# A change to a kernel

A Trainium2 kernel in raw Bass. Each change is traced through the code before it is run; then its result is given, and at the end why.

## The inputs

From the reference program:

~~~python
D_MODEL = 1024
BATCH = 1
SEQ = 256
DEPTH = 2
HEAD_DIM = 64
GRID_W = 64
Q_BLOCK = 128
EPS = 1e-6
NEG_BIG = -1e30
F_MIN = 1e-6
A_HEADS = 6
A_KV_HEADS = 2
ROPE_THETA = 10000.0
B_HEADS = 4
B_KEY_DIM = 64
B_CHUNK = 64
C_HEADS = 6
C_KV_HEADS = 2
C_BRANCHES = ((128, 1), (512, 4), (2048, 16))
D_FF = 2816
CONV_W = 3
A_W = A_HEADS * HEAD_DIM
B_W = B_HEADS * HEAD_DIM
B_K = B_HEADS * B_KEY_DIM
C_W = C_HEADS * HEAD_DIM
MIX_W = A_W + B_W + C_W
SPLITS = (A_W, A_KV_HEADS * HEAD_DIM, A_KV_HEADS * HEAD_DIM,
          B_K, B_K, B_K, B_W, B_W,
          C_W, C_KV_HEADS * HEAD_DIM, C_KV_HEADS * HEAD_DIM)
IN_W = sum(SPLITS)
CONV_CH = 512
CONV_K = 3
FOX_HEADS = 8
FOX_WIDTH = FOX_HEADS * HEAD_DIM
EVEN_IN = 3 * CONV_CH + 3 * FOX_WIDTH + FOX_HEADS
NSA_GROUPS = 4
NSA_HPG = 4
NSA_HEADS = NSA_GROUPS * NSA_HPG
NSA_WIDTH = NSA_HEADS * HEAD_DIM
NSA_KV = NSA_GROUPS * HEAD_DIM
CMP_LEN = 32
CMP_STRIDE = 16
SLC_LEN = 64
SLC_TOPN = 16
WINDOW = 512
SLC_QCHUNK = 16
def setup_inputs(seed=0):
    out = dict(first_inputs(seed))
    for name, value in second_inputs(seed + 1).items():
        if name != "x":
            out[name + "_2"] = value
    return out
def setup_inputs(seed=0):
    import zlib
    import numpy as np
    out = dict(_drawn_inputs(seed))
    spreads = {}
    factors = {'norm_g': 4.089,
     'a_q_norm': 8.0,
     'a_k_norm': 8.0,
     'b_out_norm': 8.0,
     'c_q_norm': 8.0,
     'c_k_norm': 8.0,
     'conv_b': 5.767,
     'ada_b_2': 5.015,
     'norm_g_2': 2.739,
     'even_q_g_2': 56.248,
     'even_k_g_2': 56.525,
     'odd_b_gate_2': 64.0,
     'odd_q_g_2': 47.817,
     'odd_k_g_2': 43.206,
     'odd_cmp_pos_2': 50.295,
     'rel_table_2': 26.28,
     'even_b_f_2': 30.912,
     'odd_cmp_w1_2': 3.312,
     'odd_cmp_w2_2': 2.738,
     'peer_w_q_2': 3.102,
     'peer_keys_2': 3.149,
     'peer_u_2': 3.807,
     'peer_v_2': 3.122}
    for name, (base, spread) in spreads.items():
        noise = np.random.default_rng([zlib.crc32(name.encode()), seed]).standard_normal(out[name].shape)
        drawn = base * np.exp(spread * noise) if base else spread * noise
        out[name] = jnp.asarray(drawn.astype(out[name].dtype))
    for name, factor in factors.items():
        out[name] = (out[name] * factor).astype(out[name].dtype)
    return out
~~~

## The kernel

This version passes the check below. Parts that the changes do not touch are left out, as marked.

~~~python
import math
from contextlib import ExitStack
import numpy as np
import concourse.bass as bass
from concourse import mybir
F32 = mybir.dt.float32
U32 = mybir.dt.uint32
ALU = mybir.AluOpType
ACT = mybir.ActivationFunctionType
AX = mybir.AxisListType
P = 128
D = 1024
T = 256
HD = 64
DC = D // P
TT = T // P
DEPTH = 2
# ... lines 18 to 20 left out
FF = 2816
FC = FF // P
GRID_W = 64
# ... lines 24 to 30 stand in the diff
PH, NK, TOPK = 8, 128, 16
U_IN, U_OUT, U_UP, U_DOWN = 22, DC, 2 * FC, FC
U_LAYER = U_IN + U_OUT + U_UP + U_DOWN
U_FOX = 25 + DC
U_NSA = 21 + 8 + DC
U_PQ = DC
B_FOX = DEPTH * U_LAYER
B_PEER = (B_FOX + U_FOX + U_PQ, B_FOX + U_FOX + U_PQ + 2 * NK + U_NSA + U_PQ)
B_NSA = B_PEER[0] + 2 * NK
NG = NK // RING
def columns():
    at, n = {}, 0
# ... lines 43 to 53 left out
        at[name] = n
# ... lines 55 to 63 left out
N_CONST = _n
# ... lines 65 to 131 left out
def lay_out(x):
    A = np.asarray
# ... lines 134 to 136 left out
    xT = g["x"][0].T.reshape(DC, P, T).transpose(1, 0, 2)
# ... lines 138 to 182 left out
    for l in range(DEPTH):
        w = g["w_in"][l]
        cut = np.split(w, np.cumsum([384, 128, 128, 256, 256, 256, 256, 256, 384, 128]), 1)
# ... lines 186 to 193 left out
        rows = g["w_out"][l].reshape(16, HD, D)
# ... lines 195 to 227 left out
    rows = g["odd_w_out_2"][0].reshape(16, HD, D)
# ... lines 229 to 245 left out
def build(nc, io, out):
    ctx = ExitStack()
    with ctx:
        sb = lambda name, shape, dt=F32: ctx.enter_context(nc.sbuf_tensor(name, shape, dt))
        sems = {}
        def sem(name):
            if name not in sems:
                sems[name] = ctx.enter_context(nc.semaphore(name))
            return sems[name]
        ring = sb("ring", [P, RING, DC, P])
        xT = sb("xT", [P, DC, T])
        hT = sb("hT", [P, DC, T])
        consts = sb("consts", [P, N_CONST])
        params = sb("params", [P, N_COL])
        mod = sb("mod", [P, 2 * DEPTH, 6, DC])
        gscale = sb("gscale", [P, 2 * DEPTH, 2, DC])
        std = sb("std", [P, T])
        rstd = sb("rstd", [P, T])
        epsc = sb("epsc", [P, 1])
        sums = sb("sums", [P, 4, 2])
# ... lines 266 to 271 stand in the diff
            n = int(np.prod(shape))
            v = arena[:, top[0]:top[0] + n]
            top[0] += n
            assert top[0] <= 128 * T, top[0]
            if len(shape) == 1:
                return v
            names = "abcde"[:len(shape)]
            return v.rearrange(f"p ({' '.join(names)}) -> p {' '.join(names)}", **dict(zip(names[1:], shape[1:])))
        const = lambda name: consts[:, CONST[name][0]:CONST[name][1]]
        ident, ones, blk, rot = const("ident"), const("ones"), const("blk"), const("rot")
        cos, sin, iota, half, lvl = const("cos"), const("sin"), const("iota"), const("half"), const("lvl")
        sel8 = const("sel8").rearrange("p (h m) -> p h m", h=8)
        cmask = const("cmask").rearrange("p (t n) -> p t n", t=TT)
        def col(name, l=None, k=0, n=1):
# ... lines 286 to 292 stand in the diff
        lmask = mixc[:, N_ALIBI:N_ALIBI + N_LM].rearrange("p (l t) -> p l t", l=7)
        causal = mixc[:, N_ALIBI + N_LM:]
        common = top[0]
        mixT = place(DC, T)
        sq = place(DC, T)
        levels = top[0]
        dl = place(2, 4, T)
        eq, ek = place(2, 4, T), place(2, 4, T)
        after_levels, top[0] = top[0], levels
# ... lines 302 to 307 left out
        top[0] = after_levels
        mixers = top[0]
# ... lines 310 to 321 left out
        first_end = top[0]
        top[0] = mixers
# ... lines 324 to 329 stand in the diff
        rsF = place(8, T)
        kzF = place(4, 2, T)
        vF = place(4, TT, 2, P)
        cum, lsig, fzero = place(T), place(T), place(T)
        top[0] = mixers
# ... lines 335 to 340 left out
        top[0] = 0
# ... lines 342 to 351 left out
        gates = place(TT, 48)
# ... lines 353 to 356 left out
        acts_g = arena[:, :].rearrange("p (g k t) -> p g k t", k=RING, t=T)
        top[0] = NK // 2 * T
# ... lines 359 to 370 left out
        chosen = place(TT, 3, PH, TOPK)
        gsum = place(TT, PH)
        chT = sb("chT", [P, 3, T])
        keysb = sb("keysb", [P, 2 * NK])
# ... lines 375 to 381 stand in the diff
        PTb = lambda u: lev[1][:, 512 * (u % 2):512 * (u % 2) + 512].rearrange("p (h c q) -> p h c q", h=2, c=2)
        job = {}
        NATT = 12
# ... lines 385 to 387 left out
        for l in range(DEPTH):
            plan(("norm", 2 * l), 1)
            plan(("in", l), U_IN // 2)
# ... lines 391 to 431 left out
        def units_of(l):
            us = []
            for q, kz, v, al, o in ((rawA, kzA, vA, None, 0), (rawC, kzC, vC, alibi, 5)):
                for p in range(3):
                    for t in range(TT):
                        b = None if al is None else al[:, p::3, window(t)]
                        us.append(Unit(q[:, p, t * P:(t + 1) * P], kz, v, b, mixT[:, o + p, t * P:(t + 1) * P]))
            return us
# ... lines 440 to 444 left out
        def nsa_units():
            us = []
            for c in range(8):
                g2, j = c // 4, c % 4
                for t in range(TT):
                    for br in range(2):
                        at = (8 * g2 + j) * 3 + 1 + br
                        us.append(Unit(rawQ[:, c, t * P:(t + 1) * P], kzN[:, br, g2], vN[:, br, g2],
                                       bias[:, 2 * c:2 * c + 2, :] if t else bias[:, 2 * c:2 * c + 2, P:T],
                                       mixT[:, c, t * P:(t + 1) * P], gate=gates[:, t, at:at + 13:12],
                                       pre=(Vc[:, g2, j], pcT[:, t, g2]) if br == 0 else None,
                                       first=br == 0, last=br == 1))
            return us
# ... lines 458 to 463 stand in the diff
            def seq(ins, signal=chain, value=None):
                if value is None:
                    n[signal] = n.get(signal, 0) + 1
                    ins.then_inc(sem(signal), 1)
                    eng.wait_ge(sem(signal), n[signal])
                else:
                    ins.then_inc(signal, 1)
                    eng.wait_ge(signal, value)
# ... lines 472 to 489 stand in the diff
                    sp.wait_ge(sem("units_used"), u - RING + 1)
# ... lines 491 to 507 stand in the diff
                    groups = src[p].rearrange("(g k) p n -> g k p n", k=RING)
                    with sp.Fori(0, NG) as g:
                        for k in range(RING):
                            sp.wait_ge(sem("units_used"), g * RING + (base + k - RING + 1))
                            sp.dma_start(ring[:, (base + k) % RING].rearrange("p (o c) n -> p o (c n)", o=1),
                                         groups[bass.ds(g, 1), k].rearrange("o p n -> p o n"))\
                                .then_inc(sem(f"unit_in{(base + k) % RING}"), 16)
            sp.dma_start(keysb[:, :], io["small"][:, 2 * P:4 * P]).then_inc(sem("keys_in"), 16)
            sp.dma_start(w2bd[:, :, :].rearrange("p a m -> p (a m)"), io["small"][:, 0:2 * P]).then_inc(sem("w2_in"), 16)
            for k in range(U_FOX + U_PQ):
                load_unit(io["stream_fox"][k], B_FOX + k)
            load_experts(0)
            for k in range(U_NSA + U_PQ):
                load_unit(io["stream_nsa"][k], B_NSA + k)
                if k == 0:
                    sp.wait_ge(sem("sums_y"), 1)
                    sp.dma_start(relc, io["rel"]).then_inc(sem("rel_in"), 16)
                    sp.dma_start(keysb[:, :], io["small"][:, 4 * P:6 * P]).then_inc(sem("keys_in"), 16)
            load_experts(1)
            sp.wait_ge(sem("x_ready"), 8)
            sp.dma_start(out, xT[:, :, :]).then_inc(sem("out_written"), 16)
            sp.wait_ge(sem("out_written"), 16)
        @ex.tensor
        def _(pe):
            state = {"unit": -1, "pending": False}
            def mm(o, lhsT, rhs, start=True, stop=True, signal=None, **kw):
                ins = nc.tensor.matmul(o, lhsT, rhs, start=start, stop=stop, **kw)
                if signal is not None:
                    ins.then_inc(signal, 1)
                elif state["pending"]:
                    ins.then_inc(sem("units_used"), 1)
                    state["pending"] = False
            def next_unit():
# ... lines 541 to 544 left out
                pe.wait_ge(sem(f"unit_in{u % RING}"), 16 * (u // RING + 1))
# ... lines 546 to 574 left out
            def level(l, k):
# ... lines 576 to 578 left out
                if l > 0 and k < 2:
                    pe.wait_ge(sem("pt_ready"), l * NATT)
# ... lines 581 to 591 left out
            def attention(name, us, u0):
# ... lines 593 to 632 left out
            pe.wait_ge(sem("consts_in"), 16)
            for l in range(DEPTH):
# ... lines 635 to 670 left out
                pe.wait_ge(*freed("att", l, NATT - 1))
                pe.wait_ge(*freed("att", l, NATT - 2))
# ... lines 673 to 682 left out
                for k in range(4):
                    b = open_job("down", l, k)
                    for j in range(2):
                        for c in range(FC):
                            at = (2 * k + j) * FC + c
                            if at % 8 == 0:
                                w = next_unit()
                            if k == 0 and j == 0:
                                pe.wait_ge(sem("z_ready"), l * FC + c + 1)
                            mm(b[:, j * T:(j + 1) * T], w[:, at % 8], zT[:, c], c == 0, c == FC - 1,
                               filled("down", l, k)[0] if j and c == FC - 1 else None)
            def scores_of_keys(p):
                pe.wait_ge(sem("keys_in"), 16 * (p + 1))
                for k in range(4):
                    b = open_job("pq", p, k)
                    tile_T(b, 0, hT, None, first=k == 0, h0=8 * (5 + 2 * p))
                    tile_T(b, 1, hT, filled("pq", p, k)[0])
# ... lines 700 to 706 left out
                        mm(b[:, j * T:(j + 1) * T], qP[:, h, (k // 4) * P:(k // 4 + 1) * P], keysb[:, :],
                           signal=filled("ps", p, k)[0] if j else None)
            def experts(p):
# ... lines 710 to 719 stand in the diff
                            for c in range(DC):
                                ins = nc.tensor.matmul(banks[k // 2][:, (k % 2) * T:(k % 2 + 1) * T],
                                                       ring[:, u % RING, c], hT[:, c], start=c == 0, stop=c == DC - 1)
                                if c == 0:
# ... lines 724 to 762 stand in the diff
                state["pending"] = False
            def mm_(o, lhsT, rhs, signal=None):
                ins = nc.tensor.matmul(o, lhsT, rhs, start=True, stop=True)
                if signal is not None:
                    ins.then_inc(signal, 1)
# ... lines 768 to 882 left out
        def _(act):
            seq = counter(act, "act_chain")
            A = nc.scalar.activation
            def wait(*sv):
                act.wait_ge(*sv)
            def norm(o):
                if o:
                    wait(sem("x_ready"), o)
                A(sq, xT[:, :, :], ACT.Square).then_inc(sem("sq_ready"), 1)
# ... lines 892 to 895 left out
                for c in range(DC):
                    wait(sem("h_scaled"), 8 * o + c + 1)
                    A(hT[:, c], hT[:, c], ACT.Identity, bias=mod[:, l, 3 * w, c:c + 1]).then_inc(sem("h_ready"), 1)
            def drain(dst, *j):
                wait(*filled(*j))
                A(dst, bank_of(*j)[:, :], ACT.Copy).then_inc(freed(*j)[0], 1)
            def roots(dst, name, l, n):
                for i in range(n):
                    wait(*filled(name, l, i))
                    A(dst[:, 2 * i:2 * i + 2], bank_of(name, l, i)[:, :].rearrange("p (a t) -> p a t", a=2), ACT.Sqrt,
                      bias=epsc[:, :], scale=1.0 / HD).then_inc(freed(name, l, i)[0], 1)
# ... lines 907 to 919 left out
            def attention(name, us, u0):
                n, jobs = len(us), 0
                ends = []
                mids = 0
                for un in us:
                    if un.last:
                        ends.append(filled(*name, jobs))
                        jobs += 1
                    else:
                        mids += 1
                        ends.append((sem("pv_mid"), mids))
                for step in range(n + 2):
                    if step < n:
                        u, nk = u0 + step, keys_of(us[step])
                        wait(sem("max_ready"), u + 1)
                        if u >= 3:
                            wait(sem("pt_filled"), u - 2)
                        for hh in range(2):
                            A(pr[:, u % 3, hh, 0:nk], sc[:, u % 2, hh, 0:nk], ACT.Exp, bias=nmax[:, u % 4, hh:hh + 1],
                              accum_out=sums[:, u % 4, hh:hh + 1]).then_inc(sem("exp_ready"), 1)
                    if 0 <= step - 2 < n:
                        u = u0 + step - 2
                        nc_ = keys_of(us[step - 2]) // P
                        wait(sem("pt_filled"), u + 1)
                        if step - 2 >= 2:
                            wait(*ends[step - 4])
                        A(pt[:, u % 2, :, 0:nc_], PTb(u)[:, :, 0:nc_], ACT.Copy).then_inc(sem("pt_ready"), 1)
            def experts(p):
# ... lines 948 to 955 left out
                if p == 0:
                    act.sem_inc(sem("act_freed"), 4)
                def gelu(g0, g1):
                    with act.Fori(g0, g1) as g:
                        for k in range(4):
# ... lines 961 to 970 stand in the diff
                        .then_inc(sem("chosen_T"), 1)
# ... lines 972 to 985 stand in the diff
                wait(sem("f_ready"), l + 1)
                A(C2, fk, ACT.Ln).then_inc(sem("logf"), 1)
                drain(qB[:, 0:2], "in", l, 2)
                drain(qB[:, 2:4], "in", l, 3)
                for k in range(4, 11):
                    if k < 6:
                        drain(rawA[:, 2 * (k - 4):2 * (k - 4) + 2], "in", l, k)
                    elif k < 8:
                        drain(rawC[:, 2 * (k - 6):2 * (k - 6) + 2], "in", l, k)
                    elif k == 8:
                        wait(*filled("in", l, k))
                        b = bank_of("in", l, k)
                        for i, v in enumerate((vA, vC)):
                            for hh in range(2):
                                src = b[:, i * T:(i + 1) * T].rearrange("p (t c) -> p t c", t=TT)[:, :, hh * HD:(hh + 1) * HD]
                                ins = A(v[:, :, hh, hh * HD:(hh + 1) * HD], src, ACT.Copy)
                                last = i == 1 and hh == 1
                                ins.then_inc(freed("in", l, k)[0] if last else sem("act_free"), 1)
                    elif k == 9:
                        wait(*filled("in", l, k))
                        b = bank_of("in", l, k)
                        for i in range(2):
                            for hh in range(2):
                                src = b[:, i * T:(i + 1) * T].rearrange("p (t c) -> p t c", t=TT)[:, :, hh * HD:(hh + 1) * HD]
                                ins = A(vB[:, :, 2 * i + hh, hh * HD:(hh + 1) * HD], src, ACT.Copy)
                                last = i == 1 and hh == 1
                                ins.then_inc(freed("in", l, k)[0] if last else sem("vz_ready") if i == 1 and hh == 0 else sem("act_free"), 1)
# ... lines 1013 to 1033 left out
                act.sem_inc(freed("ob", l, 0)[0], 1)
                wait(*filled("statB", l, 0))
                A(rsq[:, 0:2], bank_of("statB", l, 0)[:, :].rearrange("p (a t) -> p a t", a=2), ACT.Sqrt,
                  bias=epsc[:, :], scale=1.0 / HD).then_inc(freed("statB", l, 0)[0], 1)
                A(gB, gB, ACT.Silu).then_inc(sem("gate_silu"), 1)
                norm(2 * l + 1)
                for k in range(FC):
# ... lines 1041 to 1044 left out
                    for hh in range(2):
                        n = hh * FC + k
                        A(cv[:, g % 4, hh], bank_of("up", l, k)[:, hh * T:(hh + 1) * T], ACT.Identity,
                          bias=col("cb", l, n), scale=col("cw1", l, n)).then_inc(sem("conv_mid"), 1)
                    if k:
# ... lines 1050 to 1053 left out
                        A(sa[:, gp % 2], cv[:, gp % 4, 0], ACT.Silu).then_inc(sem("a_silu"), 1)
                gp = l * FC + FC - 1
                wait(*freed("up", l, FC - 1))
                wait(sem("z_ready"), gp - 1)
                A(sa[:, gp % 2], cv[:, gp % 4, 0], ACT.Silu).then_inc(sem("a_silu"), 1)
# ... lines 1059 to 1083 left out
            A(lsig, lsig, ACT.Exp, scale=-1.0).then_inc(sem("f_e"), 1)
# ... lines 1085 to 1116 left out
            A(gates, gates, ACT.Exp).then_inc(sem("g_exp"), 1)
            for kv in range(2):
# ... lines 1119 to 1123 left out
                if kv == 0:
                    act.sem_inc(sem("hid_ready"), 1)
# ... lines 1126 to 1132 left out
            act.sem_inc(sem("kcsq_ready"), 1)
# ... lines 1134 to 1150 left out
            A(kcrs, bank_of("statK", 0)[:, 0:2 * N_CMP].rearrange("p (c n) -> p c n", c=2), ACT.Sqrt, bias=epsc[:, :],
              scale=1.0 / HD).then_inc(freed("statK", 0)[0], 1)
# ... lines 1153 to 1161 left out
        def _(pool):
            G = nc.gpsimd
            seq = counter(pool, "pool_chain")
            def attention(name, us, u0):
                for k in range(len(us)):
                    u = u0 + k
                    pool.wait_ge(sem("rinv_ready"), u + 1)
                    if u >= 3:
                        pool.wait_ge(sem("pt_filled"), u - 2)
                    for hh in range(2):
                        ins = G.tensor_scalar(dg[:, u % 3, hh], ident, rinv[:, u % 4, hh:hh + 1], None, ALU.mult)
                        ins.then_inc(sem("diag_ready") if hh else sem("diag_half"), 1)
            pool.wait_ge(sem("consts_in"), 16)
            for l in range(DEPTH):
                for k in range(8):
                    pool.wait_ge(sem("decays"), (l * 8 + k + 1) * 4)
                    pool.wait_ge(sem("keys_ready"), l + 1)
                    G.tensor_tensor(ek[:, k % 2], ek[:, k % 2], fk, ALU.mult).then_inc(sem("keys_decayed"), 1)
                attention(("att", l), units_of(l), l * NATT)
                for k in range(FC):
                    g = l * FC + k
                    pool.wait_ge(sem("a_silu"), g + 1)
                    G.tensor_tensor(zT[:, k], sa[:, g % 2], cv[:, g % 4, 1], ALU.mult).then_inc(sem("z_ready"), 1)
# ... lines 1185 to 1202 stand in the diff
        @ex.vector
        def _(dve):
            V = nc.vector
            seq = counter(dve, "dve_chain")
            def wait(*sv):
                dve.wait_ge(*sv)
            ada_n = [0]
# ... lines 1210 to 1218 stand in the diff
            def mods(l, a, b):
                m = mod[:, l, a:b]
                seq(V.tensor_tensor(m, m, col("bada", l, a * DC, (b - a) * DC).rearrange("p (a c) -> p a c", c=DC), ALU.add))
                for w in range(2):
                    if a <= 3 * w + 1 < b:
                        g = col(f"ng{w + 1}", l, 0, DC) if l < DEPTH else col("png", None, ((l - DEPTH) * 2 + w) * DC, DC)
                        seq(V.tensor_scalar(gscale[:, l, w], mod[:, l, 3 * w + 1], 1.0, None, ALU.add))
                        seq(V.tensor_tensor(gscale[:, l, w], gscale[:, l, w], g, ALU.mult))
            def norm(o):
                l, w = o // 2, o % 2
                wait(*freed("norm", o, 0))
                seq(V.reciprocal(rstd[:, :], std[:, :]))
# ... lines 1231 to 1238 stand in the diff
                        n = 2 * k + j
                        ins = V.scalar_tensor_tensor(out=xT[:, n], in0=b[:, j * T:(j + 1) * T],
                                                     scalar=mod[:, l, which, n:n + 1], in1=xT[:, n],
                                                     op0=ALU.mult, op1=ALU.add)
                        if j == 1:
                            ins.then_inc(freed(*name, k)[0], 1)
                        else:
# ... lines 1246 to 1257 stand in the diff
                        if b is None:
                            seq(V.tensor_scalar(sc[:, u % 2], S(u), SCALE, None, ALU.mult), "scores_read")
                        else:
                            seq(V.scalar_tensor_tensor(out=sc[:, u % 2, :, 0:nk], in0=S(u)[:, :, 0:nk], scalar=SCALE, in1=b,
                                                       op0=ALU.mult, op1=ALU.add), "scores_read")
                        seq(V.tensor_reduce(nmax[:, u % 4], sc[:, u % 2, :, 0:nk], AX.X, ALU.max))
                        seq(V.tensor_scalar(nmax[:, u % 4], nmax[:, u % 4], -1.0, None, ALU.mult), "max_ready")
                    if 0 <= step - 1 < n:
                        u = u0 + step - 1
                        wait(sem("exp_ready"), 2 * (u + 1))
                        if u >= 4:
                            wait(sem("diag_ready"), u - 3)
                        gate = us[step - 1].gate
                        if gate is None:
                            seq(V.reciprocal(rinv[:, u % 4], sums[:, u % 4]), "rinv_ready")
                        else:
                            seq(V.reciprocal(rinv[:, u % 4], sums[:, u % 4]))
                            seq(V.tensor_tensor(rinv[:, u % 4], rinv[:, u % 4], gate, ALU.mult), "rinv_ready")
                    if 0 <= step - 4 < n and us[step - 4].last:
                        j = (*name, jobs)
                        jobs += 1
                        wait(*filled(*j))
                        seq(V.tensor_copy(us[step - 4].out, bank_of(*j)[:, 0:P]), *freed(*j))
# ... lines 1281 to 1294 left out
            seq(V.tensor_scalar(lbt[:, 6:8], lbt[:, 4:6], -1.0, 1.0, ALU.mult, ALU.add))
            wait(sem("c_silu"), 1)
            do_ada(16)
# ... lines 1298 to 1306 stand in the diff
                    wait(sem("consts_in"), 16)
                for k in range(2):
                    wait(*filled("in", l, k))
# ... lines 1310 to 1312 left out
                    dve.sem_inc(sem("fx_ready"), 1)
# ... lines 1314 to 1326 left out
                wait(sem("mixc_in"), 16)
# ... lines 1328 to 1366 left out
                seq(V.tensor_scalar(kzA[:, 0], rawA[:, 3], half[:, 0:1], None, ALU.mult))
                seq(V.tensor_scalar(kzA[:, 1], rawA[:, 3], half[:, 1:2], None, ALU.mult), "qkA")
# ... lines 1369 to 1371 left out
                                           op0=ALU.mult, op1=ALU.mult))
                seq(V.scalar_tensor_tensor(out=kzC[:, 0], in0=rawC[:, 3], scalar=col("ck_lo", l), in1=rsq[:, 3],
# ... lines 1374 to 1385 stand in the diff
                    g = l * FC + k
                    wait(sem("conv_mid"), 2 * (g + 1))
                    b = bank_of("up", l, k)
                    for hh in range(2):
                        n = hh * FC + k
# ... lines 1391 to 1395 left out
                                                     in1=c[:, 0:T - 1], op0=ALU.mult, op1=ALU.add)
                        if hh:
# ... lines 1398 to 1408 stand in the diff
                for hh, g in enumerate((lo, hi)):
                    last = V.scalar_tensor_tensor(out=dst[:, :, hh], in0=raw, scalar=g, in1=rs, op0=ALU.mult, op1=ALU.mult)
# ... lines 1411 to 1413 left out
            def choose(p):
                for t in range(TT):
# ... lines 1416 to 1435 left out
                    g = chosen[:, t, 2]
# ... lines 1437 to 1440 left out
                    for s in range(2):
                        at = caf[:, t, s].rearrange("p h r -> p (h r)").unsqueeze(2).broadcast_to([P, PH * TOPK, TOPK])
                        io16 = iota[:, 0:TOPK].unsqueeze(1).broadcast_to([P, PH * TOPK, TOPK])
                        seq(V.tensor_tensor(hit, io16, at, ALU.is_equal))
# ... lines 1445 to 1450 stand in the diff
                    seq(V.tensor_tensor(g, g, gsum[:, t].unsqueeze(2).broadcast_to([P, PH, TOPK]), ALU.mult), "chosen")
# ... lines 1452 to 1485 stand in the diff
                                               scalar=mod[:, 2 + p, 5, c:c + 1], in1=xT[:, c], op0=ALU.mult, op1=ALU.add))
                dve.sem_inc(sem("x_ready"), 1)
# ... lines 1488 to 1521 left out
            dve.sem_inc(sem("vF_ready"), 1)
# ... lines 1523 to 1539 left out
            dve.sem_inc(sem("vN_ready"), 1)
# ... lines 1541 to 1546 left out
            dve.sem_inc(sem("Vc_ready"), 1)
# ... lines 1548 to 1558 left out
            dve.sem_inc(sem("kzc_ready"), 1)
# ... lines 1560 to 1582 left out
INPUTS = ("xT_in", "params", "consts", "mixer_consts", "rel", "c_rows", "ada", "small",
          "stream_first", "stream_fox", "stream_nsa", "peer_u", "peer_v")
def kernel(**inputs):
# ... lines 1586 to 1589 left out
    io = {n: nc.dram_tensor("in_" + n, arrays[n].shape, F32, kind="ExternalInput").ap() for n in INPUTS}
# ... lines 1591 to 1594 left out
~~~

## The check

Each version is built for the chip and then run in the instruction-level simulator with its race detector on. The run must end, and the outputs must be finite and agree with the reference within bounds. A version can fail by a data race, a semaphore race, a deadlock, NaN or inf, wrong values, a read of memory that it has not written, or a refusal by the build. The simulator fills memory that was never written with NaN and refuses most reads of bytes that still belong to an earlier tile.

## Change 1, to the kernel above

~~~diff
--- before.py
+++ after.py
@@ -24,7 +24,7 @@
 SCALE = HD ** -0.5
 UNIT = 1024
 RING = 8
-ADA_RING = 2
+ADA_RING = 4
 ADA = 6 * DC
 N_CMP, CMP_LEN, CMP_STRIDE = 15, 32, 16
 NSA_H, REL_BUCKETS, REL_MAX = 16, 32, 128
@@ -266,6 +266,7 @@
         nmax = sb("nmax", [P, 4, 2])
         rinv = sb("rinv", [P, 4, 2])
         lbt = sb("lbt", [P, 8, 4])
+        extra = sb("extra", [P, 2 * UNIT])
         arena = sb("arena", [P, 128 * T])
         top = [0]
         def place(*shape):
@@ -286,7 +287,7 @@
             at = COL[name if l is None else (name, l)] + k
             return params[:, at:at + n]
         crow = place(2, D)
-        ada = place(ADA_RING, D)
+        ada = place(2, D)
         junk = place(D)
         mixc = place(N_ALIBI + N_LM + N_CAUSAL)
         alibi = mixc[:, 0:N_ALIBI].rearrange("p (h x) -> p h x", h=6)
@@ -324,6 +325,11 @@
         zT = place(FC, T)
         cv = place(4, 2, T)
         sa = place(2, T)
+        top[0] = levels
+        ada_first = [place(D) for _ in range(6)]
+        top[0] = mixers
+        ada_first += [place(D) for _ in range(10)]
+        ada_slot = lambda n: ada_first[n] if n < 16 else (ada[:, n % 4] if n % 4 < 2 else extra[:, (n % 2) * D:(n % 2 + 1) * D])
         top[0] = mixers
         cbT, prod, cmid = place(4, T), place(4, T), place(4, T)
         rawF = place(8, T)
@@ -375,7 +381,9 @@
         w2bd = sb("w2bd", [P, 2, P])
         turn = sb("turn", [P, 2, 4])
         zero = sb("zero", [P, P])
-        hot = hT[:, :, :].rearrange("p (b o g) t -> p b o (g t)", b=2, o=2)
+        hot_r = extra[:, 0:8 * P].rearrange("p (b x) -> p b x", b=2)
+        hot_c = extra[:, 8 * P:12 * P].rearrange("p (b x) -> p b x", b=2)
+        HALF = NK // 2
         banks = [ctx.enter_context(nc.psum_tensor(f"bank{i}", [P, 512], F32)) for i in range(4)]
         lev = [ctx.enter_context(nc.psum_tensor(f"lev{i}", [P, 1024], F32)) for i in range(2)]
         S = lambda u: lev[0][:, 512 * (u % 2):512 * (u % 2) + 512].rearrange("p (h k) -> p h k", h=2)
@@ -458,6 +466,7 @@
         keys_of = lambda un: un.bias.shape[-1] if un.bias is not None else T
         A0, F0, N0 = 0, DEPTH * NATT, DEPTH * NATT + 8
         N_ATT = N0 + 32
+        ADA_TURNS = [[24] + [2] * FC + [7] * 4, [24] + [2] * FC + [7] * 4]
         ex = ctx.enter_context(nc.Block())
         def counter(eng, chain):
             n = {}
@@ -472,18 +481,18 @@
             return seq
         @ex.sync
         def _(sp):
-            sp.dma_start(consts[:, :], io["consts"]).then_inc(sem("consts_in"), 16)
+            sp.dma_start(crow[:, 0], io["c_rows"][:, 0]).then_inc(sem("c_in"), 16)
             sp.dma_start(params[:, :], io["params"]).then_inc(sem("params_in"), 16)
-            sp.dma_start(crow, io["c_rows"]).then_inc(sem("c_in"), 16)
-            sp.dma_start(xT[:, :, :], io["xT_in"]).then_inc(sem("x_in"), 16)
             ada_n = [0]
             def load_ada(k):
                 for _ in range(min(k, 4 * ADA - ada_n[0])):
                     n = ada_n[0]
-                    if n >= ADA_RING:
+                    if n >= 16 + ADA_RING:
                         sp.wait_ge(sem("ada_used"), n - ADA_RING + 1)
-                    sp.dma_start(ada[:, n % ADA_RING, :], io["ada"][n // ADA, n % ADA])\
-                        .then_inc(sem(f"ada_in{n % ADA_RING}"), 16)
+                    elif n >= 16:
+                        sp.wait_ge(sem("ada_used"), 16)
+                    arrived = sem(f"ada_first{n // 2}") if n < 16 else sem(f"ada_in{n % ADA_RING}")
+                    sp.dma_start(ada_slot(n), io["ada"][n // ADA, n % ADA]).then_inc(arrived, 16)
                     ada_n[0] += 1
             def load_unit(src, u):
                 if u >= RING:
@@ -491,17 +500,25 @@
                 sp.dma_start(ring[:, u % RING].rearrange("p c n -> p (c n)"), src)\
                     .then_inc(sem(f"unit_in{u % RING}"), 16)
             load_ada(16)
-            sp.dma_start(mixc, io["mixer_consts"]).then_inc(sem("mixc_in"), 16)
+            sp.dma_start(xT[:, :, :], io["xT_in"]).then_inc(sem("x_in"), 16)
+            sp.dma_start(consts[:, :], io["consts"]).then_inc(sem("consts_in"), 16)
             for l in range(DEPTH):
+                turns = iter(ADA_TURNS[l][1:])
                 for k in range(U_LAYER):
-                    u = l * U_LAYER + k
-                    load_unit(io["stream_first"][u], u)
-                    if l == 0 and k < 8:
-                        load_ada(4)
-                    if k >= U_IN + U_OUT and k < U_IN + U_OUT + U_UP and k % 2:
-                        load_ada(3 if l == 0 else 4)
-                    if k == U_LAYER - 1 and l == 1:
-                        load_ada(4 * ADA - ada_n[0])
+                    load_unit(io["stream_first"][l * U_LAYER + k], l * U_LAYER + k)
+                    if l == 0 and k == 3:
+                        sp.dma_start(mixc, io["mixer_consts"]).then_inc(sem("mixc_in"), 16)
+                    if l == 0 and k == 4:
+                        sp.dma_start(crow[:, 1], io["c_rows"][:, 1]).then_inc(sem("c2_in"), 16)
+                    if k == U_IN + 5:
+                        load_ada(ADA_TURNS[l][0])
+                    at = k - (U_IN + U_OUT)
+                    if at >= 6 and at % 2 == 0 and at < U_UP + 6:
+                        load_ada(next(turns))
+                    elif at >= U_UP + 6:
+                        load_ada(next(turns, 0))
+                for n in turns:
+                    load_ada(n)
             def load_experts(p):
                 for side, src in enumerate((io["peer_u"], io["peer_v"])):
                     base = B_PEER[p] + side * NK
@@ -710,10 +727,22 @@
                 base = B_PEER[p]
                 for k in range(4):
                     pe.wait_ge(*freed("ps", p, 4 + k))
-                def inputs(g0, g1):
+                def gates_of(half, g, k, bank):
+                    q = (2 * p + half) * (T // 4) + k
+                    g8 = (g - (NG // 2 if half == 0 else 0)) * RING
+                    pe.wait_ge(sem("hot_rows"), g8 + (q + 1))
+                    pe.wait_ge(sem("hot_cols"), g8 + (q + 1))
+                    pe.wait_ge(sem("gates_used"), g8 + (q + 1))
+                    for t in range(4):
+                        ins = nc.tensor.matmul(bank[:, t * HALF:(t + 1) * HALF], hot_r[:, k % 2, t * P:(t + 1) * P],
+                                               hot_c[:, k % 2, t * HALF:(t + 1) * HALF], start=True, stop=True)
+                    ins.then_inc(sem("gates_filled"), 1)
+                def inputs(g0, g1, gates):
                     with pe.Fori(g0, g1) as g:
                         for k in range(RING):
                             u = base + k
+                            if gates:
+                                gates_of(0, g, k, lev[k % 2])
                             pe.wait_ge(sem(f"unit_in{u % RING}"), g * 16 + 16 * (u // RING + 1))
                             if k % 2 == 0:
                                 pe.wait_ge(sem("act_freed"), g * 4 + (p * 4 * NG + k // 2 + 1))
@@ -724,39 +753,36 @@
                                     ins.then_inc(sem("units_used"), 1)
                                 if c == DC - 1 and k % 2:
                                     ins.then_inc(sem("act_filled"), 1)
-                inputs(0, NG // 2)
+                inputs(0, NG // 2, False)
                 for t in range(TT):
                     pe.wait_ge(sem("chosen"), p * TT + t + 1)
                     for o in range(3):
                         mm_(lev[t][:, o * P:(o + 1) * P], chosen[:, t, o].rearrange("p h r -> p (h r)"), ident,
                             sem("chosen_filled") if o == 2 else None)
-                inputs(NG // 2, NG)
+                pe.wait_ge(sem("chosen_T"), (p + 1) * TT)
+                inputs(NG // 2, NG, True)
+                pe.wait_ge(sem("gates_used"), (2 * p + 1) * (T // 4) + 2)
                 pe.wait_ge(sem("act_freed"), (p + 1) * 4 * NG + 4)
-                with pe.Fori(0, T // 8) as g:
-                    for k in range(2):
-                        pe.wait_ge(sem("hot_rows"), g * 2 + (p * T // 4 + k + 1))
-                        pe.wait_ge(sem("hot_cols"), g * 2 + (p * T // 4 + k + 1))
-                        pe.wait_ge(sem("gates_used"), g * 2 + (p * T // 4 + k + 1))
-                        for t in range(4):
-                            ins = nc.tensor.matmul(banks[k][:, t * P:(t + 1) * P], hot[:, k, 0, t * P:(t + 1) * P],
-                                                   hot[:, k, 1, t * P:(t + 1) * P], start=True, stop=True)
-                        ins.then_inc(sem("gates_filled"), 1)
-                pe.wait_ge(sem("chosen_T"), (p + 1) * TT)
                 for b in range(4):
                     nc.tensor.matmul(lev[b // 2][:, (b % 2) * 512:(b % 2 + 1) * 512], zero[:, :], consts[:, 0:512],
                                      start=True, stop=True)
-                pe.wait_ge(sem("gates_used"), (p + 1) * T // 4 + 2)
-                base = B_PEER[p] + NK
-                with pe.Fori(0, NG) as g:
-                    for k in range(RING):
-                        u = base + k
-                        pe.wait_ge(sem(f"unit_in{u % RING}"), g * 16 + 16 * (u // RING + 1))
-                        for c in range(DC):
-                            ins = nc.tensor.matmul(lev[c // 4][:, (c % 4) * T:(c % 4 + 1) * T], ring[:, u % RING, c],
-                                                   acts_g[:, bass.ds(g, 1), k], start=False, stop=True,
-                                                   skip_group_check=True)
-                            if c == 0:
-                                ins.then_inc(sem("units_used"), 1)
+                base2 = B_PEER[p] + NK
+                def outputs(g0, g1, gates):
+                    with pe.Fori(g0, g1) as g:
+                        for k in range(RING):
+                            u = base2 + k
+                            if gates:
+                                gates_of(1, g, k, banks[k % 2])
+                            pe.wait_ge(sem(f"unit_in{u % RING}"), g * 16 + 16 * (u // RING + 1))
+                            for c in range(DC):
+                                ins = nc.tensor.matmul(lev[c // 4][:, (c % 4) * T:(c % 4 + 1) * T], ring[:, u % RING, c],
+                                                       acts_g[:, bass.ds(g, 1), k], start=False, stop=True,
+                                                       skip_group_check=True)
+                                if c == 0:
+                                    ins.then_inc(sem("units_used"), 1)
+                outputs(0, NG // 2, True)
+                pe.wait_ge(sem("gates_used"), (2 * p + 2) * (T // 4) + 2)
+                outputs(NG // 2, NG, False)
                 nc.tensor.matmul(lev[1][:, 512:1024], zero[:, :], consts[:, 0:512], start=False, stop=True,
                                  skip_group_check=True).then_inc(sem("sums_y"), 1)
                 state["unit"] += 2 * NK
@@ -961,10 +987,11 @@
                             act.wait_ge(sem("act_filled"), g * 4 + (p * 4 * NG + k + 1))
                             A(acts_g[:, bass.ds(g, 1), 2 * k:2 * k + 2], banks[k][:, :]
                               .rearrange("p (o a t) -> p o a t", o=1, a=2), ACT.Gelu_apprx_tanh).then_inc(sem("act_freed"), 1)
+                gelu(0, NG // 2 - 2)
                 for t in range(TT):
                     wait(sem("gate_diff"), p * TT + t + 1)
                     A(chosen[:, t, 2], chosen[:, t, 2], ACT.Exp).then_inc(sem("gate_exp"), 1)
-                gelu(0, NG // 2)
+                gelu(NG // 2 - 2, NG // 2)
                 for t in range(TT):
                     wait(sem("chosen_filled"), p * TT + t + 1)
                     A(chT[:, :, t * P:(t + 1) * P], lev[t][:, 0:3 * P].rearrange("p (o q) -> p o q", o=3), ACT.Copy)\
@@ -972,14 +999,16 @@
                 gelu(NG // 2, NG)
             wait(sem("eps_set"), 1)
             wait(sem("c_in"), 16)
-            seq(A(crow, crow, ACT.Silu), "c_silu")
+            seq(A(crow[:, 0], crow[:, 0], ACT.Silu), "c_silu")
             wait(sem("params_in"), 16)
             wait(sem("lb_max"), 1)
             A(lbt[:, 2:4], lbt[:, 2:4], ACT.Exp).then_inc(sem("lb_exp"), 1)
             wait(sem("x_in"), 16)
             for l in range(DEPTH):
                 norm(2 * l)
-                wait(sem("consts_in"), 16)
+                if l == 0:
+                    wait(sem("c2_in"), 16)
+                    A(crow[:, 1], crow[:, 1], ACT.Silu).then_inc(sem("c_silu"), 1)
                 for k in range(2):
                     wait(sem("fx_ready"), 2 * l + k + 1)
                     A(fk[:, 2 * k:2 * k + 2], fk[:, 2 * k:2 * k + 2], ACT.Exp).then_inc(sem("f_exp"), 1)
@@ -1185,18 +1214,20 @@
             attention(("attF",), fox_units(), F0)
             def hot_columns(p):
                 pool.wait_ge(sem("chosen_T"), (p + 1) * TT)
-                pool.wait_ge(sem("act_filled"), (p + 1) * 4 * NG)
                 cols = chT[:, 1].rearrange("p (g k t) -> p g k t", k=2, t=4)
-                with pool.Fori(0, T // 8) as g:
-                    for k in range(2):
-                        pool.wait_ge(sem("gates_used"), g * 2 + (p * T // 4 + k + 1))
-                        pool.sem_inc(sem("pool_step"), 1)
-                        G.tensor_copy(turn[:, k:k + 1], cols[:, bass.ds(g, 1), k]).then_inc(sem("turn"), 1)
-                        pool.wait_ge(sem("turn"), g * 2 + (p * T // 4 + k + 1))
-                        pool.sem_inc(sem("pool_step"), 1)
-                        for t in range(4):
-                            ins = G.tensor_scalar(hot[:, k, 1, t * P:(t + 1) * P], iota, turn[:, k, t:t + 1], None, ALU.is_equal)
-                        ins.then_inc(sem("hot_cols"), 1)
+                for half in range(2):
+                    q = (2 * p + half) * (T // 4)
+                    with pool.Fori(0, T // 8) as g:
+                        for k in range(2):
+                            pool.wait_ge(sem("gates_used"), g * 2 + (q + k + 1))
+                            pool.sem_inc(sem("pool_step"), 1)
+                            G.tensor_copy(turn[:, k:k + 1], cols[:, bass.ds(g, 1), k]).then_inc(sem("turn"), 1)
+                            pool.wait_ge(sem("turn"), g * 2 + (q + k + 1))
+                            pool.sem_inc(sem("pool_step"), 1)
+                            for t in range(4):
+                                ins = G.tensor_scalar(hot_c[:, k, t * HALF:(t + 1) * HALF], iota[:, half * HALF:(half + 1) * HALF],
+                                                      turn[:, k, t:t + 1], None, ALU.is_equal)
+                            ins.then_inc(sem("hot_cols"), 1)
             hot_columns(0)
             attention(("attN",), nsa_units(), N0)
             hot_columns(1)
@@ -1210,9 +1241,14 @@
             def do_ada(k):
                 for _ in range(min(k, 4 * ADA - ada_n[0])):
                     n = ada_n[0]
-                    wait(sem(f"ada_in{n % ADA_RING}"), 16 * (n // ADA_RING + 1))
+                    if n < 16:
+                        wait(sem(f"ada_first{n // 2}"), 32)
+                    else:
+                        wait(sem(f"ada_in{n % ADA_RING}"), 16 * ((n - 16) // ADA_RING + 1))
+                    if n == DEPTH * ADA:
+                        wait(sem("c_silu"), 2)
                     l, ch = n // ADA, n % ADA
-                    seq(V.tensor_tensor_reduce(out=junk, in0=ada[:, n % ADA_RING], in1=crow[:, l // DEPTH], scale=1.0,
+                    seq(V.tensor_tensor_reduce(out=junk, in0=ada_slot(n), in1=crow[:, l // DEPTH], scale=1.0,
                                                scalar=0.0, op0=ALU.mult, op1=ALU.add,
                                                accum_out=mod[:, l, ch // DC, ch % DC:ch % DC + 1]), "ada_used")
                     ada_n[0] += 1
@@ -1231,8 +1267,9 @@
                 for c in range(DC):
                     V.scalar_tensor_tensor(out=hT[:, c], in0=xT[:, c], scalar=gscale[:, l, w, c:c + 1], in1=rstd[:, :],
                                            op0=ALU.mult, op1=ALU.mult).then_inc(sem("h_scaled"), 1)
-            def residual(name, l, which):
+            def residual(name, l, which, beside=(0, 0, 0, 0)):
                 for k in range(4):
+                    do_ada(beside[k])
                     wait(*filled(*name, k))
                     b = bank_of(*name, k)
                     for j in range(2):
@@ -1246,12 +1283,13 @@
                             ins.then_inc(sem("x_half"), 1)
                 wait(*freed(*name, 3))
                 dve.sem_inc(sem("x_ready"), 1)
-            def attention(name, us, u0):
+            def attention(name, us, u0, beside=0):
                 n, jobs = len(us), 0
                 for step in range(n + 4):
                     if step < n:
                         u = u0 + step
                         b, nk = us[step].bias, keys_of(us[step])
+                        do_ada(beside)
                         wait(sem("scores_filled"), u + 1)
                         if u >= 2:
                             wait(sem("exp_ready"), 2 * (u - 1))
@@ -1298,9 +1336,6 @@
             mods(0, 0, 2)
             for l in range(DEPTH):
                 norm(2 * l)
-                if l == 0:
-                    do_ada(32)
-                    mods(0, 2, 6)
                 for z in (vA, vC, vB, Cx[:, :, 0:1]):
                     seq(V.memset(z, 0.0))
                 if l == 0:
@@ -1374,12 +1409,14 @@
                                            op0=ALU.mult, op1=ALU.mult))
                 seq(V.scalar_tensor_tensor(out=kzC[:, 1], in0=rawC[:, 3], scalar=col("ck_hi", l), in1=rsq[:, 3],
                                            op0=ALU.mult, op1=ALU.mult), "qkC")
-                attention(("att", l), units_of(l), l * NATT)
+                attention(("att", l), units_of(l), l * NATT, ADA_TURNS[l][0] // NATT)
                 wait(*freed("statB", l, 0))
                 seq(V.reciprocal(rsq[:, 0:2], rsq[:, 0:2]))
                 seq(V.scalar_tensor_tensor(out=oB, in0=oB, scalar=col("bo", l), in1=rsq[:, 0:2], op0=ALU.mult, op1=ALU.mult))
                 wait(sem("gate_silu"), l + 1)
                 seq(V.tensor_tensor(mixT[:, 3:5], oB, gB, ALU.mult), "mixB")
+                if l == 0:
+                    mods(0, 2, 5)
                 residual(("out", l), l, 2)
                 norm(2 * l + 1)
                 for k in range(FC):
@@ -1398,11 +1435,12 @@
                             seq(fin, freed("up", l, k)[0], freed("up", l, k)[1])
                         else:
                             seq(fin)
-                    do_ada(3 if l == 0 else 4)
+                    do_ada(ADA_TURNS[l][1 + k])
+                if l == 0:
+                    mods(0, 5, 6)
+                residual(("down", l), l, 5, ADA_TURNS[l][1 + FC:])
                 if l == 0:
                     mods(1, 0, 6)
-                residual(("down", l), l, 5)
-            do_ada(4 * ADA - ada_n[0])
             mods(2, 0, 6)
             mods(3, 0, 6)
             def k_norms(dst, raw, rs, lo, hi):
@@ -1445,6 +1483,8 @@
                         h4 = hit.rearrange("p (h r) a -> p h r a", h=PH)
                         seq(V.tensor_tensor(h4, h4, sif[:, t, :, s].unsqueeze(2).broadcast_to([P, PH, TOPK, TOPK]), ALU.mult))
                         seq(V.tensor_reduce(chosen[:, t, s].rearrange("p h r -> p (h r)"), hit, AX.X, ALU.add))
+                for t in range(TT):
+                    g = chosen[:, t, 2]
                     wait(sem("gate_exp"), p * TT + t + 1)
                     seq(V.tensor_reduce(gsum[:, t], g, AX.X, ALU.add))
                     seq(V.reciprocal(gsum[:, t], gsum[:, t]))
@@ -1452,34 +1492,38 @@
             def experts(p):
                 choose(p)
                 wait(sem("chosen_T"), (p + 1) * TT)
-                wait(sem("act_freed"), 4 + (p + 1) * 4 * NG)
                 if p == 0:
                     dve.sem_inc(sem("gates_used"), 2)
                 def rows(k, of):
                     for t in range(4):
-                        ins = V.tensor_scalar(hot[:, k, 0, t * P:(t + 1) * P], iota, of(0, t), of(2, t), ALU.is_equal, ALU.mult)
+                        ins = V.tensor_scalar(hot_r[:, k, t * P:(t + 1) * P], iota, of(0, t), of(2, t), ALU.is_equal, ALU.mult)
                     ins.then_inc(sem("hot_rows"), 1)
-                def weigh(k, dst):
-                    V.tensor_tensor(dst, banks[k][:, :].rearrange("p (o t j) -> p o t j", o=1, t=4), dst, ALU.mult)\
-                        .then_inc(sem("gates_used"), 1)
-                n0 = p * T // 4
-                by_token = arena[:, :].rearrange("p (j g k t) -> p g k t j", j=NK, k=2, t=4)
-                rows(0, lambda o, t: chT[:, o, t:t + 1])
                 odd = chT[:, :, 0:T - 8].rearrange("p o (g k t) -> p o g k t", k=2, t=4)
                 even = chT[:, :, 8:T].rearrange("p o (g k t) -> p o g k t", k=2, t=4)
-                with dve.Fori(0, T // 8 - 1) as g:
-                    dve.wait_ge(sem("gates_used"), g * 2 + (n0 + 2))
-                    rows(1, lambda o, t: odd[:, o, bass.ds(g, 1), 1, t])
-                    dve.wait_ge(sem("gates_filled"), g * 2 + (n0 + 1))
-                    weigh(0, by_token[:, bass.ds(g, 1), 0])
-                    rows(0, lambda o, t: even[:, o, bass.ds(g, 1), 0, t])
-                    dve.wait_ge(sem("gates_filled"), g * 2 + (n0 + 2))
-                    weigh(1, by_token[:, bass.ds(g, 1), 1])
-                rows(1, lambda o, t: chT[:, o, T - 4 + t:T - 3 + t])
-                dve.wait_ge(sem("gates_filled"), n0 + T // 4 - 1)
-                weigh(0, by_token[:, T // 8 - 1:T // 8, 0])
-                dve.wait_ge(sem("gates_filled"), n0 + T // 4)
-                weigh(1, by_token[:, T // 8 - 1:T // 8, 1])
+                for half in range(2):
+                    q = (2 * p + half) * (T // 4)
+                    bank = (lev, banks)[half]
+                    by_token = arena[:, half * HALF * T:(half + 1) * HALF * T]\
+                        .rearrange("p (j g k t) -> p g k t j", j=HALF, k=2, t=4)
+                    def weigh(k, dst):
+                        V.tensor_tensor(dst, bank[k][:, 0:4 * HALF].rearrange("p (o t j) -> p o t j", o=1, t=4), dst, ALU.mult)\
+                            .then_inc(sem("gates_used"), 1)
+                    wait(sem("act_freed"), 4 + p * 4 * NG + (half + 1) * 2 * NG)
+                    rows(0, lambda o, t: chT[:, o, t:t + 1])
+                    with dve.Fori(0, T // 8 - 1) as g:
+                        dve.wait_ge(sem("gates_used"), g * 2 + (q + 2))
+                        rows(1, lambda o, t: odd[:, o, bass.ds(g, 1), 1, t])
+                        dve.wait_ge(sem("gates_filled"), g * 2 + (q + 1))
+                        weigh(0, by_token[:, bass.ds(g, 1), 0])
+                        dve.wait_ge(sem("gates_used"), g * 2 + (q + 3))
+                        rows(0, lambda o, t: even[:, o, bass.ds(g, 1), 0, t])
+                        dve.wait_ge(sem("gates_filled"), g * 2 + (q + 2))
+                        weigh(1, by_token[:, bass.ds(g, 1), 1])
+                    rows(1, lambda o, t: chT[:, o, T - 4 + t:T - 3 + t])
+                    dve.wait_ge(sem("gates_filled"), q + T // 4 - 1)
+                    weigh(0, by_token[:, T // 8 - 1:T // 8, 0])
+                    dve.wait_ge(sem("gates_filled"), q + T // 4)
+                    weigh(1, by_token[:, T // 8 - 1:T // 8, 1])
                 wait(sem("sums_y"), p + 1)
                 for c in range(DC):
                     seq(V.scalar_tensor_tensor(out=xT[:, c], in0=lev[c // 4][:, (c % 4) * T:(c % 4 + 1) * T],
~~~

### Trace

1. The hunks, in order.
- `ADA_RING = 4`: sets the ada ring depth and its semaphores.
- `extra`: new SBUF, 2048 floats (8 KiB) per partition.
- `ada = place(2, D)`: the same arena size as before.
- `ada_first`, `ada_slot`: 16 one-time slots, 6 over `levels` and 10 over `mixers`, then a ring of two `ada` rows and two `extra` halves.
- `hot_r`, `hot_c`, `HALF`: the hot rows leave `hT` for `extra`.
- `ADA_TURNS`: `[24] + [2]*22 + [7]*4` per layer.
- SP: load order, split `crow` loads (`c_in`, `c2_in`), `load_ada` pacing.
- PE: gates made inside `inputs` and `outputs`, in `lev` for half 0 and `banks` for half 1.
- ACT: gelu split at group 6; `crow[:, 1]` Silu moved after `norm(0)`.
- Pool: `hot_columns` in two halves.
- DVE: `do_ada` waits, `beside` in `attention` and `residual`, moved `mods`, split `choose`, `weigh` per half.

2. First 16 rows. `dl`, `eq` and `ek` are 2·4·256 = 2048 floats each, 6144 in all, so six rows of 1024 exactly fill `levels`. Could these rows be overwritten before DVE reads them? `do_ada(16)` uses `seq`, which waits on each result. The `V.memset` of `vA`, `vC`, `vB` follows on DVE, and ACT drains need "in" matmuls, hence `hT`, hence `h_scaled`, which DVE issues after `mods(0, 0, 2)`. The printed writers come later. Some lines near 1281 to 1294 are left out.

3. Arrival semaphores. `ada_first{n // 2}` receives two DMAs of 16, and DVE waits 32 before reading either row. That is the full count, which the Trainium skill's page "DMA: Bandwidth & Descriptors" requires for landed data. For n ≥ 16 the value is `16 * ((n - 16) // ADA_RING + 1)`: n=16 waits 16, n=20 waits 32. Load 20 itself waits `ada_used` ≥ 17, so only one load per slot is in flight. This is consistent.

4. Do the `mods` calls have their columns? DVE has done 16, then 12·2 = 24 in attention: 40 = 5·8, enough for `mods(0, 2, 5)`. After the up loop the count is 84, above the 48 needed by `mods(0, 5, 6)`. After the down turns it is 112, above the 96 needed by `mods(1, 0, 6)`. Layer 1 reaches 136, 180 and then 192, capped by `4 * ADA`. Chunk 96 first needs `crow[:, 1]`, and `if n == DEPTH * ADA: wait(sem("c_silu"), 2)` covers it.

5. SP is one ordered stream carrying both unit loads and ada loads. Can a `load_ada` wait block a unit on which that wait depends? The attention turn: at `k == U_IN + 5` = 27, unit 27 has been loaded and n=16..39 follow. Load 20 needs `ada_used` 17, produced by `do_ada(2)` at step 0 of attention, before any score wait. Attention itself takes no weight units, and the "in" units 0..21 are already loaded. The last load, n=39, needs 36, reached within the 12 steps. No cycle here.

6. The up turns: `at` = 6, 8, ..., 48 gives 22 turns of 2. Turn j loads n = 40+2j and 41+2j after unit 36+2j. The second needs `ada_used` ≥ 38+2j, which DVE reaches after up job j−1. That job uses units up to 29+2j, already loaded. At j=0 the need is 38, and attention left 40. At j=10 it needs 58, reached after job 9. At j=21 it needs 80, reached after job 20. This part also flows.

7. The down turns. `elif at >= U_UP + 6: load_ada(next(turns, 0))` starts at `at` = 50, and the four sevens land on `at` = 50, 51, 52, 53. Down unit d is loaded at `at` = 44 + d, so the sevens follow d = 6, 7, 8, 9. The rows are 84..90, 91..97, 98..104 and 105..111.

DVE takes them through `do_ada(beside[k])`, which stands before `wait(*filled(*name, k))`. Its batch k therefore begins only after residual k−1 has passed its own `filled` wait.

8. PE's needs: `at = (2 * k + j) * FC + c`, with a `next_unit()` every 8 tiles. Job 0 covers tiles 0..43, units d = 0..5. Job 1 covers tiles 44..87, with `next_unit` at 48, 56, 64, 72, 80, that is d = 6, 7, 8, 9, 10. Its `filled` increment sits on tile 87 (j=1, c=21), which uses d = 10.

9. Run SP against this.
- After d=6: n=84..87 need `ada_used` 81..84, which are met. n=88..90 need 85..87, met as DVE runs `beside[0]`. That batch ends at `ada_used` = 91.
- After d=7: n=91..94 need 88..91, met. n=95 needs 92, from `beside[1]`, after residual 0. Job 0 needs only d ≤ 5, so it completes. `beside[1]` ends with `ada_used` = 98.
- After d=8: n=98..101 need 95..98, met. n=102 needs `n - ADA_RING + 1` = 99.

Count 99 is the consumption of row 98, the first row of `beside[2]`. DVE reaches it only after `filled("down", 0, 1)`.

10. Is there a way out? PE's job 1 needs d=9 at tile 72 and d=10 at tile 80. Unit d=9 is issued at `at` = 53 and d=10 at `at` = 54, both behind the stalled wait for n=102 on SP. PE waits `unit_in`, DVE waits job 1, and SP waits DVE. Only `do_ada` signals "ada_used" in the printed lines. Eight unit slots do not help, because SP never reaches the d=9 load. The cycle does not depend on timing: SP, PE and DVE all wait for ever in layer 0.

11. The remaining places, briefly. `crow[:, 1]` is loaded and signalled by `c2_in` before its Silu. `hot_r` and `hot_c` use `extra`, whose last ada row DVE consumes before the first `dve.sem_inc(sem("gates_used"), 2)`, and Pool waits `gates_used`. PE half 0 runs g = 8..15 with `g8` = 0..56, so its waits run 1..64, matching 64 quads; half 1 has q = 64. `weigh` of half 0 waits `act_freed` 4 + 32 = 36, which is eight groups of gelu plus the seed. Four products of 64 columns take 256 of 512 in a bank. No earlier fault shows.

12. The SBUF total cannot be formed from the printed lines, so a build refusal over the 8 KiB of `extra` remains a small chance. The certain fault on every schedule is the cycle in step 9, met in layer 0's down projection, long before the experts run. The forecast is a deadlock.

Verdict before the run: it deadlocks (chance of passing: 4 in 100).

### Result

The version deadlocked.

~~~text
DeadlockException: Deadlock detected!
simulate(): machine quiescent with 56 timeline(s) still parked — deadlock:
  core 0 I-10303: parked on SemWait { wait: SyncWait { sync_type: semaphore, id: 135, ant_name: Some("filled0"), wait_mode: sem_ge_imm, wait_value: Some(16), wait_reg: None }, receive_overhead_ns: 7 }
  core 0 I-2467: parked on SemWait { wait: SyncWait { sync_type: semaphore, id: 115, ant_name: Some("unit_in3"), wait_mode: sem_ge_imm, wait_value: Some(176), wait_reg: None }, receive_overhead_ns: 29 }
[cut]
~~~

## Trying a fix

Step 9 found this fault. "unit_in3" at 176 = 16 * (83 // 8 + 1) is PE's wait for unit 83, down unit d=9, stuck behind the load of row 102. "filled0" at 16 is likely DVE's wait for down job 1; SP's own line is cut.

~~~diff
--- before.py
+++ after.py
@@ -516,5 +516,5 @@
                     if at >= 6 and at % 2 == 0 and at < U_UP + 6:
                         load_ada(next(turns))
-                    elif at >= U_UP + 6:
+                    elif at >= U_UP + 6 and at % 5 == 0:
                         load_ada(next(turns, 0))
                 for n in turns:
~~~

The sevens now follow d=6, 11, 16 and 21. Batches 1, 2 and 3 need residuals 0, 1 and 2, whose jobs end at d=5, 10 and 16, all issued by then. PE needs no later ada row for these jobs, so no reverse cycle appears. Row counts and slots stay the same, and layer 1 still ends at 192. The remaining risk is a fault hidden until now in the next layer, the left-out lines or the experts' gates. Chance of passing: 72 in 100.

The patched version passed the check.

The run bears out the cause: moving the last three sevens alone was enough, and the patched version passed, though it was not run on a chip. The patch cures the fault; it adds no wait and keeps the ring of four, the turns and the counts. It gives up some lead of the later rows' loads over the weight units. The reading of "filled0" as DVE's wait for down job 1 was a guess, so marked. No other printed place needs mending.

## Why change 1 failed

The rule comes from the code: SP issues in one order, so a weight unit behind a blocked `sp.wait_ge(sem("ada_used"), n - ADA_RING + 1)` is not loaded until that wait passes. Before the change no ada load stood between two down units: the rows came before the first unit, after each of layer 0's first eight units and during the up units, and the last call stood after layer 1's last unit. A chip would hang too: the Trainium skill's page "Debugging Trainium Hangs" lists unsatisfiable semaphore waits as a cause.

The trace in hindsight. The forecast was right, and by the real cause: steps 9 and 10 decided it.

Step 6 is false in three places: its rule "which DVE reaches after up job j−1", "At j=10 it needs 58, reached after job 9" and "At j=21 it needs 80, reached after job 20". Job k leaves 42 + 2k, so from j=2 on the need 38 + 2j is reached after job j−2: 58 comes after job 8 and 80 after job 19. The conclusion stands, with more slack.

Step 2 partly rested on left-out lines, as it said. The patched version settles step 12's doubt: with the same `extra`, it built.

To carry over. When two load streams share one issuing queue and one is paced by a consumer, check at each paced batch that every row it waits to be used can be used with only the units already issued on that queue.
